# Differential attention: four-slot probability and softmax-statistics buffers, with the transpose, probability copy, value product and output copy each moved one trip later

A Trainium2 kernel in raw Bass, reviewed for correctness before it was run.

## The reference

~~~python
import math
import jax, jax.numpy as jnp
from jax import lax
import numpy as np
D_MODEL = 1024
BATCH = 1
SEQ = 128
DEPTH = 4
DEC_BATCH = 1
DEC_SEQ = 256
PAST_LEN = 128
GRID_W = 64
N_MIXERS = 3
N_A = (DEPTH + 2) // 3
N_B = (DEPTH + 1) // 3
N_C = DEPTH // 3
N_MOD = 9
D_FF = ((8 * D_MODEL // 3 + 127) // 128) * 128
EPS = 1e-6
H_A = D_MODEL // 128
DK_A = 128
DV_A = 128
INNER_A = H_A * DV_A
CONV_K = 5
CHUNK = 64
H_B = D_MODEL // 128
DH_B = 64
Q_BLOCK = 128
ROPE_BASE = 10000.0
POOL_WINDOWS = (2, 4, 8, 16)
POOL_GW = D_MODEL // 4
kernel_name = 'hybrid_diffusion_prefix_trunk_step'
F32 = jnp.float32
def _rms(x, g):
    xf = x.astype(F32)
    y = xf * lax.rsqrt(jnp.mean(xf * xf, axis=-1, keepdims=True) + EPS) * g.astype(F32)
    return y.astype(x.dtype)
def _l2(x):
    xf = x.astype(F32)
    return xf * lax.rsqrt(jnp.sum(xf * xf, axis=-1, keepdims=True) + EPS)
def _modulation(cond, w, b):
    m = jax.nn.silu(cond) @ w + b
    return m.reshape(cond.shape[0], 1, N_MOD, D_MODEL)
def _adanorm(x, g, shift, scale):
    return _rms(x, g) * (1.0 + scale) + shift
def _half_ffn(x, m, j0, g, wg, wu, wd):
    h = _adanorm(x, g, m[:, :, j0], m[:, :, j0 + 1])
    f = (jax.nn.silu(h @ wg) * (h @ wu)) @ wd
    return x + 0.5 * m[:, :, j0 + 2] * f
def _dwconv_centred(x, w):
    k, ch = w.shape
    return lax.conv_general_dilated(x, w[:, None, :].astype(x.dtype), window_strides=(1,),
                                    padding=[(k // 2, k // 2)],
                                    dimension_numbers=('NWC', 'WIO', 'NWC'),
                                    feature_group_count=ch)
def _chunk_gated_delta(q, k, v, g, beta, s0):
    b, l, h, dk = q.shape
    dv = v.shape[-1]
    n = l // CHUNK
    ch = lambda t: t.reshape(b, n, CHUNK, h, t.shape[-1]).transpose(1, 0, 3, 2, 4)
    cg = lambda t: t.reshape(b, n, CHUNK, h).transpose(1, 0, 3, 2)
    q, k, v = ch(q) * (dk ** -0.5), ch(k), ch(v)
    gcum = jnp.cumsum(cg(g), axis=-1)
    beta = cg(beta)
    idx = jnp.arange(CHUNK)
    incl = idx[:, None] >= idx[None, :]
    strict = idx[:, None] > idx[None, :]
    diff = gcum[..., :, None] - gcum[..., None, :]
    decay = jnp.where(incl, jnp.exp(jnp.where(incl, diff, 0.0)), 0.0)
    kb = k * beta[..., None]
    lmat = jnp.where(strict, jnp.einsum('nbhid,nbhjd->nbhij', kb, k) * decay, 0.0)
    amat = lmat + jnp.eye(CHUNK, dtype=F32)
    rhs = jnp.concatenate([v * beta[..., None], kb * jnp.exp(gcum)[..., None]], axis=-1)
    sol = lax.linalg.triangular_solve(amat, rhs, left_side=True, lower=True, unit_diagonal=True)
    u, w = sol[..., :dv], sol[..., dv:]
    attn = jnp.einsum('nbhid,nbhjd->nbhij', q, k) * decay
    qg = q * jnp.exp(gcum)[..., None]
    kd = k * jnp.exp(gcum[..., -1:] - gcum)[..., None]
    glast = jnp.exp(gcum[..., -1])
    def step(s, xs):
        u_i, w_i, attn_i, qg_i, kd_i, gl_i = xs
        v_new = u_i - jnp.einsum('bhcd,bhde->bhce', w_i, s)
        o = jnp.einsum('bhcd,bhde->bhce', qg_i, s) + jnp.einsum('bhij,bhje->bhie', attn_i, v_new)
        s = s * gl_i[..., None, None] + jnp.einsum('bhcd,bhce->bhde', kd_i, v_new)
        return s, o
    s_fin, o = lax.scan(step, s0, (u, w, attn, qg, kd, glast))
    o = o.transpose(1, 0, 3, 2, 4).reshape(b, l, h, dv)
    return o, s_fin
def _gated_deltanet(h, w_in, conv_w, a_log, dt_bias, norm_g, w_out, s0_f, s0_b):
    b, l, _ = h.shape
    proj = h @ w_in
    qkv = jax.nn.silu(_dwconv_centred(proj[..., :3 * INNER_A], conv_w))
    z = proj[..., 3 * INNER_A:4 * INNER_A].reshape(b, l, H_A, DV_A)
    ab = proj[..., 4 * INNER_A:].astype(F32).reshape(b, l, 2, 2, H_A)
    q = _l2(qkv[..., :INNER_A].reshape(b, l, H_A, DK_A))
    k = _l2(qkv[..., INNER_A:2 * INNER_A].reshape(b, l, H_A, DK_A))
    v = qkv[..., 2 * INNER_A:].astype(F32).reshape(b, l, H_A, DV_A)
    g = -jnp.exp(a_log.astype(F32)) * jax.nn.softplus(ab[:, :, :, 0] + dt_bias.astype(F32))
    beta = jax.nn.sigmoid(ab[:, :, :, 1])
    o_f, s_f = _chunk_gated_delta(q, k, v, g[:, :, 0], beta[:, :, 0], s0_f.astype(F32))
    rev = lambda t: jnp.flip(t, axis=1)
    o_b, s_b = _chunk_gated_delta(rev(q), rev(k), rev(v), rev(g[:, :, 1]), rev(beta[:, :, 1]),
                                  s0_b.astype(F32))
    o = o_f + rev(o_b)
    o = _rms(o, norm_g) * jax.nn.silu(z.astype(F32))
    y = o.reshape(b, l, INNER_A).astype(h.dtype) @ w_out
    return y, s_f, s_b
def _rope_1d(x, pos):
    nf = x.shape[-1] // 2
    inv = ROPE_BASE ** (-jnp.arange(nf, dtype=F32) / nf)
    ang = pos.astype(F32)[:, None] * inv
    cos = jnp.cos(ang)[None, :, None, None, :]
    sin = jnp.sin(ang)[None, :, None, None, :]
    xf = x.astype(F32)
    x1, x2 = xf[..., :nf], xf[..., nf:]
    return jnp.concatenate([x1 * cos - x2 * sin, x2 * cos + x1 * sin], axis=-1).astype(x.dtype)
def _axial_rope(x, row, col):
    half = x.shape[-1] // 2
    return jnp.concatenate([_rope_1d(x[..., :half], row), _rope_1d(x[..., half:], col)], axis=-1)
def _diff_qkv(h, w_qkv):
    b, l, _ = h.shape
    qkv = (h @ w_qkv).reshape(b, l, 3, H_B, 2, DH_B)
    return qkv[:, :, 0], qkv[:, :, 1], qkv[:, :, 2].reshape(b, l, H_B, 2 * DH_B)
def _diff_lambda(lam_p, lam_init):
    lp = lam_p.astype(F32)
    return jnp.exp(jnp.sum(lp[0] * lp[1])) - jnp.exp(jnp.sum(lp[2] * lp[3])) + lam_init
def _diff_attend(q, k, v, lam, lam_init, norm_g, w_out):
    b, lq = q.shape[:2]
    nb = lq // Q_BLOCK
    qb = jnp.moveaxis(q.reshape(b, nb, Q_BLOCK, H_B, 2, DH_B), 1, 0)
    scale = DH_B ** -0.5
    def blk(qi):
        s = jnp.einsum('bqhcd,bkhcd->bhcqk', qi, k).astype(F32) * scale
        p = jax.nn.softmax(s, axis=-1)
        a = (p[:, :, 0] - lam * p[:, :, 1]).astype(v.dtype)
        return jnp.einsum('bhqk,bkhe->bqhe', a, v)
    o = lax.map(blk, qb)
    o = jnp.moveaxis(o, 0, 1).reshape(b, lq, H_B, 2 * DH_B)
    o = _rms(o, norm_g) * (1.0 - lam_init)
    return o.reshape(b, lq, H_B * 2 * DH_B) @ w_out
def _pool_mixer(h, w_pool, scale):
    b, l, d = h.shape
    hf = h.astype(F32)
    cs = jnp.concatenate([jnp.zeros((b, 1, d), F32), jnp.cumsum(hf, axis=1)], axis=1)
    t = jnp.arange(l)
    parts = []
    for gi, win in enumerate(POOL_WINDOWS):
        sl = slice(gi * POOL_GW, (gi + 1) * POOL_GW)
        lo = jnp.clip(t - win // 2, 0, l)
        hi = jnp.clip(t + win // 2, 0, l)
        cnt = (hi - lo).astype(F32)[None, :, None]
        csg = cs[:, :, sl]
        parts.append((csg[:, hi] - csg[:, lo]) / cnt - hf[:, :, sl])
    dlt = jnp.stack(parts, axis=2)
    y = jnp.einsum('blgc,gce->blge', dlt, w_pool.astype(F32)).reshape(b, l, d) * scale.astype(F32)
    return y.astype(h.dtype)
def setup_inputs(seed: int = 0) -> dict:
    key = jax.random.key(seed)
    ks = iter(jax.random.split(key, 40))
    D = D_MODEL
    def nrm(shape, s=1.0):
        return jax.random.normal(next(ks), shape, F32) * s
    inp = {}
    inp['x_prompt'] = nrm((BATCH, SEQ, D))
    inp['x_sample'] = nrm((DEC_BATCH, DEC_SEQ, D))
    inp['state_a'] = nrm((DEC_BATCH, N_A, 2, H_A, DK_A, DV_A), 0.1)
    inp['cache_k'] = nrm((DEC_BATCH, N_B, PAST_LEN, H_B, 2 * DH_B))
    inp['cache_v'] = nrm((DEC_BATCH, N_B, PAST_LEN, H_B, 2 * DH_B))
    inp['c'] = nrm((DEC_BATCH, D))
    inp['c_ctx'] = nrm((D,))
    inp['w_mod'] = nrm((DEPTH, D, N_MOD * D), 0.5 * D ** -0.5)
    inp['b_mod'] = nrm((DEPTH, N_MOD * D), 0.01)
    inp['norm_g'] = 1.0 + nrm((DEPTH, 3, D), 0.02)
    inp['ffn_wg'] = nrm((DEPTH, 2, D, D_FF), D ** -0.5)
    inp['ffn_wu'] = nrm((DEPTH, 2, D, D_FF), D ** -0.5)
    inp['ffn_wd'] = nrm((DEPTH, 2, D_FF, D), D_FF ** -0.5)
    inp['a_w_in'] = nrm((N_A, D, 4 * INNER_A + 4 * H_A), D ** -0.5)
    inp['a_conv'] = nrm((N_A, CONV_K, 3 * INNER_A), CONV_K ** -0.5)
    a_val = jax.random.uniform(next(ks), (N_A, 2, H_A), F32, minval=1.0, maxval=16.0)
    inp['a_A_log'] = jnp.log(a_val)
    dt = jnp.exp(jax.random.uniform(next(ks), (N_A, 2, H_A), F32,
                                    minval=math.log(1e-3), maxval=math.log(1e-1)))
    inp['a_dt_bias'] = dt + jnp.log(-jnp.expm1(-dt))
    inp['a_norm_g'] = 1.0 + nrm((N_A, DV_A), 0.02)
    inp['a_w_out'] = nrm((N_A, INNER_A, D), INNER_A ** -0.5)
    inp['b_w_qkv'] = nrm((N_B, D, 3 * H_B * 2 * DH_B), D ** -0.5)
    inp['b_lam'] = nrm((N_B, 4, DH_B), 0.1)
    inp['b_norm_g'] = 1.0 + nrm((N_B, 2 * DH_B), 0.02)
    inp['b_w_out'] = nrm((N_B, H_B * 2 * DH_B, D), (H_B * 2 * DH_B) ** -0.5)
    inp['c_w_pool'] = nrm((N_C, 4, POOL_GW, POOL_GW), POOL_GW ** -0.5)
    inp['c_scale'] = 1.0 + nrm((N_C, D), 0.02)
    inp['final_g'] = 1.0 + nrm((D,), 0.02)
    return inp
def reference(x_prompt, x_sample, state_a, cache_k, cache_v, c, c_ctx, w_mod, b_mod, norm_g,
              ffn_wg, ffn_wu, ffn_wd, a_w_in, a_conv, a_A_log, a_dt_bias, a_norm_g, a_w_out,
              b_w_qkv, b_lam, b_norm_g, b_w_out, c_w_pool, c_scale, final_g):
    bp, lp, _ = x_prompt.shape
    bs, ls, _ = x_sample.shape
    rows = ls // GRID_W
    row_pos = jnp.repeat(jnp.arange(rows), GRID_W)
    col_pos = jnp.tile(jnp.arange(GRID_W), rows)
    xp, xs = x_prompt, x_sample
    new_sa, new_k, new_v = [], [], []
    for i in range(DEPTH):
        kind, slot = i % N_MIXERS, i // N_MIXERS
        mp = _modulation(c_ctx[None, :], w_mod[i], b_mod[i])
        ms = _modulation(c, w_mod[i], b_mod[i])
        xp = _half_ffn(xp, mp, 0, norm_g[i, 0], ffn_wg[i, 0], ffn_wu[i, 0], ffn_wd[i, 0])
        xs = _half_ffn(xs, ms, 0, norm_g[i, 0], ffn_wg[i, 0], ffn_wu[i, 0], ffn_wd[i, 0])
        hp = _adanorm(xp, norm_g[i, 1], mp[:, :, 3], mp[:, :, 4])
        hs = _adanorm(xs, norm_g[i, 1], ms[:, :, 3], ms[:, :, 4])
        if kind == 0:
            wa = (a_w_in[slot], a_conv[slot], a_A_log[slot], a_dt_bias[slot], a_norm_g[slot], a_w_out[slot])
            z0 = jnp.zeros((bp, H_A, DK_A, DV_A), F32)
            yp, s_f, s_b = _gated_deltanet(hp, *wa, z0, z0)
            ys, _, _ = _gated_deltanet(hs, *wa, state_a[:, slot, 0], state_a[:, slot, 1])
            new_sa.append(jnp.stack([s_f, s_b], axis=1))
        elif kind == 1:
            lam_init = 0.8 - 0.6 * math.exp(-0.3 * i)
            lam = _diff_lambda(b_lam[slot], lam_init)
            qp, kp, vp = _diff_qkv(hp, b_w_qkv[slot])
            yp = _diff_attend(qp, kp, vp, lam, lam_init, b_norm_g[slot], b_w_out[slot])
            qs, ks_, vs = _diff_qkv(hs, b_w_qkv[slot])
            qs = _axial_rope(qs, row_pos, col_pos)
            ks_ = _axial_rope(ks_, row_pos, col_pos)
            ck = cache_k[:, slot].reshape(bs, cache_k.shape[2], H_B, 2, DH_B).astype(ks_.dtype)
            k_all = jnp.concatenate([ks_, ck], axis=1)
            v_all = jnp.concatenate([vs, cache_v[:, slot].astype(vs.dtype)], axis=1)
            ys = _diff_attend(qs, k_all, v_all, lam, lam_init, b_norm_g[slot], b_w_out[slot])
            new_k.append(kp.reshape(bp, lp, H_B, 2 * DH_B))
            new_v.append(vp)
        else:
            yp = _pool_mixer(hp, c_w_pool[slot], c_scale[slot])
            ys = _pool_mixer(hs, c_w_pool[slot], c_scale[slot])
        xp = xp + mp[:, :, 5] * yp
        xs = xs + ms[:, :, 5] * ys
        xp = _half_ffn(xp, mp, 6, norm_g[i, 2], ffn_wg[i, 1], ffn_wu[i, 1], ffn_wd[i, 1])
        xs = _half_ffn(xs, ms, 6, norm_g[i, 2], ffn_wg[i, 1], ffn_wu[i, 1], ffn_wd[i, 1])
    y_prompt = _rms(xp, final_g)
    y_sample = _rms(xs, final_g)
    state_a_new = jnp.stack(new_sa, axis=1)
    cache_k_new = jnp.stack(new_k, axis=1)
    cache_v_new = jnp.stack(new_v, axis=1)
    return (y_prompt, y_sample, state_a_new, cache_k_new, cache_v_new)
_drawn_inputs = setup_inputs
def setup_inputs(seed=0):
    import zlib
    import numpy as np
    out = dict(_drawn_inputs(seed))
    spreads = {}
    factors = {'a_norm_g': 8.0, 'b_norm_g': 92.78, 'c_scale': 138.377, 'final_g': 21.105}
    for name, (base, spread) in spreads.items():
        noise = np.random.default_rng([zlib.crc32(name.encode()), seed]).standard_normal(out[name].shape)
        drawn = base * np.exp(spread * noise) if base else spread * noise
        out[name] = __import__('jax').numpy.asarray(drawn.astype(out[name].dtype))
    for name, factor in factors.items():
        out[name] = (out[name] * factor).astype(out[name].dtype)
    return out
~~~

## The kernel before

This version passed the check below.

Parts that the change does not touch are left out, as marked.

~~~python
import math
import numpy as np
import concourse.bass as bass
from concourse import mybir
from concourse.alu_op_type import AluOpType as ALU
F32 = mybir.dt.float32
F32R = mybir.dt.float32r
ACT = mybir.ActivationFunctionType
AX = mybir.AxisListType
P = 128
D = 1024
KT = D // P
DEPTH = 4
TP, TS = 128, 256
T = TP + TS
NT = T // P
D_FF = 2816
FT = D_FF // P
N_MOD = 9
EPS = 1e-6
HEADS = D // P
CONV = 5
PAST = 128
DH = 64
CHANNEL_SPANS = ((0, TP), (TP, T))
PART = KT * P
POOL_WINDOWS = (2, 4, 8, 16)
GROUP = 4
LEVELS = 7
AB = 4 * HEADS
MOD_TILES = 2
MOD_UNITS = N_MOD * KT // MOD_TILES
MOD_PROLOGUE = 3 * KT // MOD_TILES
MOD_PER_FFN = 18
MOD_FIRST, MOD_LAST = 2, 4
assert MOD_PROLOGUE + MOD_FIRST + MOD_PER_FFN + MOD_LAST == MOD_UNITS
COL_NORM_G = 0
COL_MOD_B = COL_NORM_G + DEPTH * 3 * KT
COL_CONV = COL_MOD_B + DEPTH * N_MOD * KT
COL_A_NORM = COL_CONV + 2 * 24 * CONV
COL_B_NORM = COL_A_NORM + 2
COL_C_SCALE = COL_B_NORM + 1
COLS = COL_C_SCALE + KT
ROW_A_LOG, ROW_DT, ROW_LAM, ROWS = 0, 32, 64, 64 + 4 * DH
CONV_PAD = CONV // 2
CONV_W = CONV_PAD + TP + CONV_PAD + TS + CONV_PAD
CONV_OUT = CONV_W - 2 * CONV_PAD
CONV_PARTS = ((0, CONV_OUT // 2), (CONV_OUT // 2, CONV_OUT))
CONV_STEPS = CONV * len(CONV_PARTS)
POOL_PAD = max(POOL_WINDOWS) // 2
POOL_W = POOL_PAD + TP + POOL_PAD + TS + POOL_PAD
POOL_OUT = POOL_W - 2 * POOL_PAD
SCRATCH_W = 392
LAM_INIT = 0.8 - 0.6 * math.exp(-0.3)
AT_NEG_MAX, AT_SUM, AT_RECIP, AT_SCALED, AT_LAM, AT_NEG_LAM, AT_NORM = 16, 20, 24, 28, 30, 32, 33
def weight_phases():
    mixers = (("a_in", 11, 3), ("a_out", 3, 2)), (("b_in", 8, 3), ("b_out", 3, 2)), (("c_in", 1, 2),)
    out = []
    for layer in range(DEPTH):
        out.append(("ffn", FT, 3, 2 * layer))
        out += [(name, units, last, layer) for name, units, last in mixers[layer % 3]]
        out.append(("ffn", FT, 3, 2 * layer + 1))
    return out
class Phase:
    def __init__(self, name, units, last_parts, index, before):
        self.name, self.units, self.last_parts, self.index = name, units, last_parts, index
        self.n0 = before.n0 + before.units if before else 0
        self.parts0 = before.parts0 + 3 * before.units - (3 - before.last_parts) if before else 0
        self.missing0 = 3 * self.n0 - self.parts0
class Unit:
    def __init__(self, phase, k, body=0):
        n = phase.n0 + k
        self.phase, self.k = phase, k
        self.n = n + 2 * body
        self.slot = n % 2
        self.landed = 16 * (n // 2 + body + 1)
        self.local = k + 2 * body
# ... lines 78 to 85 left out
def build(nc, inp, out, stages=3 * DEPTH):
# ... lines 87 to 139 left out
    NORMS = stages
# ... lines 141 to 162 left out
    gate_bc = place("gate_bc", [P, 2, D])
    ident = place("ident", [P, P])
    ones = place("ones", [P, P])
    tri = place("tri", [P, 2, P])
# ... lines 167 to 177 left out
    dn_small = place("dn_small", [P, 12, NT, 2, HEADS])
    at_small = place("at_small", [P, 64])
    lam_prod = place("lam_prod", [P, 2, DH])
    region_w = top[0]
    split_hi = place("split_hi", [P, 2, 3, PART], F32R)
    split_lo = place("split_lo", [P, 2, 3, PART], F32R)
    region_r = top[0]
    KB = 1024
    scratch = place("scratch", [P, 4, SCRATCH_W], at=region_r + 48 * KB)
    diag = place("diag", [P, 2, KT, P], at=region_r)
    res_tmp = place("res_tmp", [P, 3, 512], at=region_r + 12 * KB)
    xhat = place("xhat", [P, NT, D], at=region_r + 24 * KB)
    silu_g = place("silu_g", [P, 2, T], at=region_r + 36 * KB)
    hidden = place("hidden", [P, 2, T], at=region_r + 39 * KB)
    hid_hi = place("hid_hi", [P, 2, T], F32R, at=region_r + 42 * KB)
    hid_lo = place("hid_lo", [P, 2, T], F32R, at=region_r + 45 * KB)
    final_row = place("final_row", [P, D], at=region_r)
    mod_junk = place("mod_junk", [P, D], at=region_r + 8 * KB)
    mod_prod = place("mod_prod", [P, 2, D], at=region_r + 24 * KB)
    mod_at = [region_w + 8 * KB * i for i in range(6)] + [region_a + 8 * KB * i for i in range(4)]
    mod_first = [place(f"mod_first{i}", [P, MOD_TILES, D], at=at) for i, at in enumerate(mod_at)]
    level_mask = place("level_mask", [P, 2, LEVELS, P], at=region_m + 8 * KB)
    qkvz = place("qkvz", [P, 4 * HEADS, T], at=region_r)
    dn_o = place("dn_o", [P, NT, HEADS, P], at=region_r + 24 * KB)
    dn_k = place("dn_k", [P, NT, HEADS, P], at=region_a)
    dn_v = place("dn_v", [P, NT, HEADS, P], at=region_a + 12 * KB)
    state = place("state", [P, 2, HEADS, P], at=region_w)
    work = [[place(f"work_{d}_{i}", [P, GROUP, P], at=region_w + (8 + 20 * d + 2 * i) * KB) for i in range(10)]
            for d in range(2)]
    sq_tmp = place("sq_tmp", [P, NT, HEADS, P], at=region_r + 12 * KB)
    at_q = place("at_q", [P, NT, D], at=region_r)
    at_k = place("at_k", [P, NT, D], at=region_r + 12 * KB)
    at_v = place("at_v", [P, NT, D], at=region_r + 24 * KB)
    past_k = place("past_k", [P, D], at=region_r + 36 * KB)
    past_v = place("past_v", [P, D], at=region_r + 40 * KB)
    at_o = place("at_o", [P, NT, HEADS, P], at=region_r)
    rope_a = place("rope_a", [P, D], at=region_r + 44 * KB)
    rope_b = place("rope_b", [P, D], at=region_r + 48 * KB)
    qT = place("qT", [P, HEADS, T], at=region_w)
    kT = place("kT", [P, HEADS, T + PAST], at=region_w + 12 * KB)
    prob = place("prob", [P, 2, 2, T], at=region_w + 28 * KB)
    probT = place("probT", [P, 2, T], at=region_w + 34 * KB)
    hpad = place("hpad", [P, KT, POOL_W], at=region_r)
    pool_tmp = place("pool_tmp", [P, 3, POOL_W], at=region_r + 14 * KB)
    inv_count = place("inv_count", [P, 4, POOL_OUT], at=region_r + 36 * KB)
    ps = [nc.alloc_psum_tensor(f"bank{i}", [P, 512], F32) for i in range(8)]
    BANK_GATE, BANK_UP = 6, 7
    NORM_BANK = (6, 7, 4, 5, 0, 1, 2, 3)
    PROJ_BANK = (6, 7, 5)
    sem = nc.alloc_semaphore
    consts_in = sem("consts_in")
    x_in = sem("x_in")
    cond_in, cond_ready = sem("cond_in"), sem("cond_ready")
    pool_init = sem("pool_init")
    raw_landed = [sem(f"raw_landed{i}") for i in range(2)]
    hi_ready, lo_ready = sem("hi_ready"), sem("lo_ready")
    part_done = [sem(f"part_done{q}") for q in range(3)]
    mod_landed = [sem(f"mod_landed{i}") for i in range(2)]
    mod_first_landed = [sem(f"mod_first_landed{i}") for i in range(len(mod_first))]
    mod_first_sum = {e: sem(f"mod_first_{e}") for e in ("dve", "mult", "act")}
    mod_sum = {e: sem(f"mod_{e}") for e in ("dve", "mult", "act")}
    mask_in = sem("mask_in")
    scale_ready, diag_ready = sem("scale_ready"), sem("diag_ready")
# ... lines 241 to 262 left out
    score_done, max_done, exp_done, prob_done = (sem(s) for s in ("score_done", "max_done", "exp_done", "prob_done"))
    pT_done, pT_copied, ao_done, ao_copied = (sem(s) for s in ("pT_done", "pT_copied", "ao_done", "ao_copied"))
    hpad_zero, hpad_ready, count_in = sem("hpad_zero"), sem("hpad_ready"), sem("count_in")
    CONSTS = 5
# ... lines 267 to 285 left out
    def mod_dve(eng, weights, landed, count, m, layer, unit):
        eng.wait_ge(landed, count)
        for i, (t, c) in enumerate(((0, 0), (1, 0), (0, 1)) if in_prologue(m) else ((0, 0), (1, 0))):
            if not (isinstance(m, int) and m == 0 and i == 0):
                eng.wait_ge(*mod_count("dve", m, i))
            eng.scalar_tensor_tensor(mod_junk[:], weights[:, t], 1.0, cond[:, c], ALU.mult, ALU.mult,
                                     accum_out=mod_column(layer, unit, t, c)).then_inc(mod_count("dve", m, 1)[0], 1)
    def mod_pool(eng, weights, landed, count, m):
        eng.wait_ge(landed, count)
# ... lines 295 to 304 left out
    def mod_act(eng, m, layer, unit):
        for i, t in enumerate((1,) if in_prologue(m) else (0, 1)):
            eng.wait_ge(*mod_count("mult", m, i + 1))
            buf = mod_prod[:, m % 2 if in_prologue(m) else i]
            eng.activation(buf, buf, ACT.Copy, accum_out=mod_column(layer, unit, t, 1)).then_inc(mod_count("act", m, 1)[0], 1)
    def mod_before(r):
        ffns = 2 * (r // 3) + (r % 3 + 1) // 2
# ... lines 312 to 317 left out
    class Steps:
        def __init__(self, eng, s):
            self.eng, self.s, self.n = eng, s, 0
        def settle(self, ins):
            self.n += 1
            ins.then_inc(self.s, 1)
            self.eng.wait_ge(self.s, self.n)
    PAIRS = [((0, 0), 0), ((0, 0), 1), ((1, 2), 0), ((1, 2), 1), ((2, 1), 0), ((2, 1), 1)]
    (W_Y, W_E, W_A, W_ATT, W_T, W_U, W_VB, W_VN, W_MASK) = range(9)
    PM_D, PM_KK, PM_KQ, N_PM = 1, 2, 3, 3
# ... lines 328 to 332 left out
    DV_KS, DV_R, DV_QS, DV_VS, DV_O, DV_STATE = 15, 16, 17, 18, 19, 20
    dv_y = lambda lev: 2 * lev + 1
    dv_t = lambda lev: 2 * lev + 2
    AC_VN = 8
    ac_u = lambda lev: lev + 1
    PO_VB, PO_STATE = 3, 9
    po_m = lambda lev: lev + 1 if lev < 2 else lev + 2
    N_MM, N_DV, N_AC, N_PO = 25, 20, 8, 9
    SM_X, SM_G, SM_GC, SM_TOTAL, SM_EG, SM_GLAST, SM_EKD, SM_BEG, SM_BETA, SM_B, SM_ABS = range(11)
# ... lines 342 to 355 left out
    def _(sp):
        def load_unit(unit):
# ... lines 358 to 377 left out
            else:
                src = inp["c_w"]
            sp.dma_start(dst, src).then_inc(raw_landed[unit.slot], 16)
        def load_mod(m, slot, layer, unit):
            sp.wait_ge(*mod_count("dve", m - 1))
            sp.wait_ge(*mod_count("mult", m - 1))
            src = inp["mod_w"][layer, bass.ds(unit, 1)].rearrange("u p c -> (u p) c")
            sp.dma_start(mod_raw[:, slot].rearrange("p t c -> p (t c)"), src).then_inc(mod_landed[slot], 16)
        sp.dma_start(cond[:].rearrange("p c k -> p (c k)"), inp["cond"].to_broadcast([P, 2 * D])).then_inc(cond_in, 16)
        for m in range(MOD_PROLOGUE):
# ... lines 388 to 436 left out
    def _(pool):
        steps = Steps(pool, pool_seq)
        stores = [0]
        pool.dma_start(cols[:], inp["cols"]).then_inc(consts_in, 16)
        pool.dma_start(ident[:], inp["ident"]).then_inc(consts_in, 16)
        for t in range(NT):
            src = inp["x_prompt"] if t == 0 else inp["x_sample"][(t - 1) * P:t * P]
# ... lines 444 to 561 left out
    def _(act):
        steps = Steps(act, act_seq)
        def round_part(unit, q):
            if q >= unit.parts:
                return
            if q == 0:
                act.wait_ge(raw_landed[unit.slot], unit.landed)
            if not unit.first_two:
                which, count = release(unit, q)
                act.wait_ge(part_done[which], count)
            w = unit.width(q)
            act.activation(split_hi[:, unit.slot, q, 0:w], raw[:, unit.slot, q, 0:w], ACT.Copy).then_inc(hi_ready, 1)
        def round_unit(unit):
            for q in range(3):
# ... lines 576 to 583 left out
        def norm(r, to_pad=False):
            act.wait_ge(*mod_count("act", mod_before(r)))
            for t in range(NT):
                if r == 0:
                    act.wait_ge(x_in, 16 * NT)
                else:
                    act.wait_ge(res_pool, NT * (r - 1) + t + 1)
                    act.wait_ge(res_dve, NT * (r - 1) + t + 1)
                act.activation(xhat[:, t], x[:, t], ACT.Square, accum_out=sumsq[:, t:t + 1]).then_inc(sumsq_ready, 1)
            if r == NORMS:
                return
# ... lines 595 to 638 left out
        def proj_a(ph):
# ... lines 640 to 672 left out
            for k in range(8, ph.units):
                unit = Unit(ph, k)
                nxt = Unit(ph, k + 1) if k + 1 < ph.units else None
                for q in range(3):
# ... lines 677 to 683 left out
                    for e in (2 * (i - 24), 2 * (i - 24) + 1):
# ... lines 685 to 687 left out
                        row = scratch[:, 2 + e % 2, 0:T]
                        steps.settle(act.activation(row, ps[e % 2][:, 0:T], ACT.Ln, bias=bias_eps[:, 0:1]))
                        act.activation(row, row, ACT.Exp, scale=-0.5).then_inc(r_ready, 1)
            def turned_values(heads):
                for h in heads:
# ... lines 693 to 696 left out
            flat = lambda i: dn_small[:, i].rearrange("p c d h -> p (c d h)")
            steps.settle(act.activation(flat(SM_ABS), flat(SM_ABS), ACT.Exp, scale=-1.0))
            act.activation(flat(SM_B), flat(SM_B), ACT.Exp, scale=-1.0)
            act.activation(at_small[:, 0:16], rows[:, ROW_A_LOG + 16 * a:ROW_A_LOG + 16 * a + 16], ACT.Exp)
            act.activation(flat(SM_ABS), flat(SM_ABS), ACT.Ln, bias=ones[:, 0:1]).then_inc(ab_exp, 1)
            turned_values(range(HEADS // 2, HEADS))
            act.wait_ge(decay_in, a + 1)
            act.activation(flat(SM_EG), flat(SM_GC), ACT.Exp)
            act.activation(flat(SM_GLAST), flat(SM_TOTAL), ACT.Exp)
            act.activation(flat(SM_EKD), flat(SM_EKD), ACT.Exp).then_inc(decay_out, 1)
        def delta_net(layer):
            a = layer // 3
            def prepare(pair):
                for d in range(2):
                    e = work[d][W_Y][:]
                    act.wait_ge(pre_dve[d], N_PV * (6 * a + pair) + PV_MIN)
                    act.activation(e, e, ACT.Exp).then_inc(pre_act[d], 1)
            prepare(0)
            for pair in range(len(PAIRS)):
# ... lines 716 to 730 left out
        def tail(layer, kind, out_ph):
# ... lines 732 to 736 left out
            for h in range(HEADS):
# ... lines 738 to 740 left out
                else:
                    act.wait_ge(otr_ready, HEADS * m + h + 1)
                    if h >= 4:
                        act.wait_ge(oT_ready, oT_base(layer) + h - 3)
                    act.activation(row, ps[6 + h % 2][:, 0:T], ACT.Copy, scale=at_small[:, AT_NORM:AT_NORM + 1]).then_inc(on_ready, 1)
                    act.wait_ge(on_ready, HEADS * layer + h + 1)
                act.activation(xT_hi[:, h], row, ACT.Copy).then_inc(ohi_ready, 1)
# ... lines 748 to 752 left out
        def attention(ph):
            act.wait_ge(lam_ready, 1)
            lam = at_small[:, AT_LAM:AT_LAM + 2]
            act.activation(lam, lam, ACT.Exp).then_inc(lam_exp, 1)
            dests = (at_q, at_k, at_v)
            for k in range(ph.units):
                unit = Unit(ph, k)
                for t in range(NT):
                    if k + 1 < ph.units:
                        round_part(Unit(ph, k + 1), t)
                    act.wait_ge(part_done[t], done(unit, t))
                    lo, end = 3 * P * k, 3 * P * (k + 1)
                    start = lo
                    while start < end:
                        stop = min(end, (start // D + 1) * D)
                        ins = act.activation(dests[start // D][:, t, start % D:start % D + stop - start],
                                             ps[PROJ_BANK[t]][:, start - lo:stop - lo], ACT.Copy)
                        start = stop
                    ins.then_inc(qkv_copied, 1)
            for h in range(HEADS):
                act.wait_ge(head_tr, 2 * h + 1)
                act.activation(qT[:, h], ps[h % 2][:, 0:T], ACT.Copy, scale=DH ** -0.5).then_inc(q_head, 1)
            items = NT * HEADS
            for i in range(items + 1):
                if i < items:
                    par, keys = i % 2, P if i % NT == 0 else T
                    act.wait_ge(max_done, i + 1)
                    if i >= 2:
                        act.wait_ge(pT_done, i - 1)
                    for c in range(2):
                        m = at_small[:, AT_NEG_MAX + 2 * par + c:AT_NEG_MAX + 2 * par + c + 1]
                        total = at_small[:, AT_SUM + 2 * par + c:AT_SUM + 2 * par + c + 1]
                        ins = act.activation(prob[:, par, c, 0:keys], ps[4 * par + c][:, 0:keys], ACT.Exp, bias=m, accum_out=total)
                    ins.then_inc(exp_done, 1)
                if i >= 1:
                    j = i - 1
                    par, keys = j % 2, P if j % NT == 0 else T
                    act.wait_ge(pT_done, j + 1)
                    if j >= 2:
                        act.wait_ge(ao_done, j - 1)
                    act.activation(probT[:, par, 0:keys], ps[4 * par + 2][:, 0:keys], ACT.Copy).then_inc(pT_copied, 1)
            act.wait_ge(ao_done, items)
            act.wait_ge(ao_copied, items)
            act.wait_ge(prob_done, items)
            act.wait_ge(cache_out, 32)
        def pooling(ph):
            round_unit(following(Unit(ph, 0)))
            layer = ph.index
            for k in range(KT):
                act.wait_ge(on_ready, KT * layer + k + 1)
                act.activation(xT_hi[:, k], scratch[:, k % 4, 0:T], ACT.Copy).then_inc(ohi_ready, 1)
        for r in range(NORMS):
            phs = by_stage[r]
            kind = phs[0].name[0]
            norm(r, to_pad=kind == "c")
            if kind == "f":
                ffn(phs[0])
# ... lines 810 to 820 left out
    def _(dve):
        steps = Steps(dve, dve_seq)
        def rest_part(unit, q):
            if q >= unit.parts:
                return
            w = unit.width(q)
            dve.wait_ge(hi_ready, unit.split_count(q))
            dve.tensor_tensor(split_lo[:, unit.slot, q, 0:w], raw[:, unit.slot, q, 0:w],
                              f32(split_hi[:, unit.slot, q, 0:w]), ALU.subtract).then_inc(lo_ready, 1)
        def rest_unit(unit):
            for q in range(3):
                rest_part(unit, q)
        def vectors(r):
# ... lines 834 to 838 left out
            b = cols[:, b0:b0 + 3 * KT].rearrange("p (k o) -> p k o", o=1).to_broadcast([P, 3 * KT, 2])
            steps.settle(dve.tensor_tensor(v, v, b, ALU.add))
        def gates(r):
            vectors(r)
            par, v0 = vec_of(r)
            gate = modv[:, par, v0 + 2 * KT:v0 + 3 * KT]
            if r % 3 != 1:
                steps.settle(dve.tensor_scalar(gate_col[:], gate, 0.5, None, ALU.mult))
            elif r == 7:
                cs = cols[:, COL_C_SCALE:COL_C_SCALE + KT].rearrange("p (k o) -> p k o", o=1).to_broadcast([P, KT, 2])
                steps.settle(dve.tensor_tensor(gate_col[:], gate, cs, ALU.mult))
            else:
                steps.settle(dve.tensor_copy(gate_col[:], gate))
            if r:
                dve.wait_ge(gate_mm, 4 * r)
            for c in range(2):
                i = ident[:].rearrange("p (o c) -> p o c", o=1).to_broadcast([P, KT, P])
                dve.tensor_tensor(diag[:, c], i, gate_col[:, :, c:c + 1].to_broadcast([P, KT, P]),
                                  ALU.mult).then_inc(diag_ready, 1)
        def scales(r):
            par, v0 = vec_of(r)
            steps.settle(dve.tensor_scalar(scale_col[:], modv[:, par, v0 + KT:v0 + 2 * KT], 1.0, None, ALU.add))
            g = cols[:, COL_NORM_G + KT * r:COL_NORM_G + KT * (r + 1)].rearrange("p (k o) -> p k o", o=1)
            dve.tensor_tensor(scale_col[:], scale_col[:], g.to_broadcast([P, KT, 2]), ALU.mult).then_inc(scale_ready, 1)
        def norm(r, to_pad=False):
# ... lines 864 to 868 left out
            for k in range(KT):
                dve.wait_ge(xn_ready, xT_base(r) + k + 1)
                row = scratch[:, k % 4, 0:T]
                steps.settle(dve.tensor_copy(xT_hi[:, k], row))
                dve.tensor_tensor(xT_lo[:, k], row, f32(xT_hi[:, k]), ALU.subtract).then_inc(xT_ready, 1)
        def ffn(ph, r):
            f = ph.index
            s0 = FT * f
            def body(b, first, last):
                if last and r + 1 < NORMS:
                    gates(r + 1)
                for u in range(2):
# ... lines 881 to 894 left out
                    if nxt:
                        rest_part(nxt, 2)
                    for step, m, slot, landed, layer in mod_steps(f, b, first, last):
                        if step == u:
                            mod_dve(dve, mod_raw[:, slot], mod_landed[slot], landed, m, layer, m - MOD_UNITS * layer)
            bodies(dve, FT // 2, body)
        def residual(r, last_unit):
# ... lines 902 to 999 left out
        def delta_net(layer):
# ... lines 1001 to 1032 left out
            for pair, (chunks, quad) in enumerate(PAIRS):
# ... lines 1034 to 1039 left out
                for lev in range(LEVELS):
# ... lines 1041 to 1045 left out
                    for d in range(2):
                        w = work[d]
                        if lev == 0:
                            own(d, dv_y(0))
                            on(d, dve.tensor_tensor(w[W_T][:], per_head(ident[:]), w[W_Y][:], ALU.subtract))
                        else:
                            mm(d, mm_z(lev))
# ... lines 1053 to 1117 left out
            if nxt:
                rest_unit(nxt)
        def attention(ph):
            lam_rows = rows[:, ROW_LAM:ROW_LAM + 4 * DH].rearrange("p (a b c) -> p a b c", a=2, b=2)
            steps.settle(dve.tensor_tensor(lam_prod[:], lam_rows[:, :, 0], lam_rows[:, :, 1], ALU.mult))
            dve.tensor_reduce(at_small[:, AT_LAM:AT_LAM + 2], lam_prod[:], AX.X, ALU.add).then_inc(lam_ready, 1)
            dve.wait_ge(lam_exp, 1)
            neg_lam = at_small[:, AT_NEG_LAM:AT_NEG_LAM + 1]
            steps.settle(dve.tensor_tensor(neg_lam, at_small[:, AT_LAM + 1:AT_LAM + 2], at_small[:, AT_LAM:AT_LAM + 1], ALU.subtract))
            steps.settle(dve.tensor_scalar(neg_lam, neg_lam, -LAM_INIT, None, ALU.add))
            steps.settle(dve.tensor_scalar(at_small[:, AT_NORM:AT_NORM + 1], cols[:, COL_B_NORM:COL_B_NORM + 1],
                                           1.0 - LAM_INIT, None, ALU.mult))
            for k in range(ph.units):
                if k + 1 < ph.units:
                    rest_unit(Unit(ph, k + 1))
                if k == 5:
                    rotate()
            for h in range(HEADS):
                dve.wait_ge(head_tr, 2 * h + 2)
                dve.tensor_copy(kT[:, h], ps[2 + h % 2][:]).then_inc(k_head, 1)
            items = NT * HEADS
            for i in range(items + 2):
                if i < items:
                    par, keys = i % 2, P if i % NT == 0 else T
                    dve.wait_ge(score_done, i + 1)
                    for c in range(2):
                        m = at_small[:, AT_NEG_MAX + 2 * par + c:AT_NEG_MAX + 2 * par + c + 1]
                        ins = dve.tensor_reduce(m, ps[4 * par + c][:, 0:keys], AX.X, ALU.max, negate=True)
                    ins.then_inc(max_done, 1)
                if 1 <= i <= items:
                    j = i - 1
                    par, keys = j % 2, P if j % NT == 0 else T
                    dve.wait_ge(exp_done, j + 1)
                    recip = at_small[:, AT_RECIP + 2 * par:AT_RECIP + 2 * par + 2]
                    second = at_small[:, AT_SCALED + par:AT_SCALED + par + 1]
                    steps.settle(dve.reciprocal(recip, at_small[:, AT_SUM + 2 * par:AT_SUM + 2 * par + 2]))
                    dve.tensor_scalar(second, recip[:, 1:2], neg_lam, None, ALU.mult)
                    p0, p1 = prob[:, par, 0, 0:keys], prob[:, par, 1, 0:keys]
                    steps.settle(dve.tensor_scalar(p0, p0, recip[:, 0:1], None, ALU.mult))
                    dve.scalar_tensor_tensor(p0, p1, second, p0, ALU.mult, ALU.add).then_inc(prob_done, 1)
                if i >= 2:
                    j = i - 2
                    dve.wait_ge(ao_done, j + 1)
                    dve.tensor_copy(at_o[:, j % NT, j // NT], ps[4 * (j % 2) + 3][:, 0:P]).then_inc(ao_copied, 1)
        def rotate():
            dve.wait_ge(qkv_copied, 6 * NT)
            groups = D // DH
            for t in range(1, NT):
                cos = rope_tab[:, t - 1, 0:1].to_broadcast([P, groups, DH])
                sin = rope_tab[:, t - 1, 1].rearrange("p (o b i f) -> p o b i f", o=1, b=2, i=2)
                for v in (at_q, at_k):
                    x3 = v[:, t].rearrange("p (g c) -> p g c", g=groups)
                    x4 = v[:, t].rearrange("p (g b i f) -> p g b i f", b=2, i=2, f=DH // 4)
                    r4 = rope_b[:].rearrange("p (g b i f) -> p g b i f", b=2, i=2, f=DH // 4)
                    dve.tensor_tensor(rope_a[:].rearrange("p (g c) -> p g c", g=groups), x3, cos, ALU.mult)
                    for i in range(2):
                        s4 = sin[:, :, :, i].to_broadcast([P, groups, 2, DH // 4])
                        ins = dve.tensor_tensor(r4[:, :, :, i], x4[:, :, :, 1 - i], s4, ALU.mult)
                    steps.settle(ins)
                    dve.tensor_tensor(v[:, t], rope_a[:], rope_b[:], ALU.add).then_inc(roped, 1)
                    dve.wait_ge(roped, 2 * (t - 1) + (1 if v is at_q else 2))
        def pooling(ph):
            layer = ph.index
# ... lines 1181 to 1185 left out
            for k in range(KT):
                dve.wait_ge(hpad_ready, k + 1)
                a, b = pool_tmp[:, 0], pool_tmp[:, 1]
                steps.settle(dve.tensor_tensor(a[:, 1:POOL_W], hpad[:, k, 0:POOL_W - 1], hpad[:, k, 1:POOL_W], ALU.add))
                reach = 1
                for _ in range(k // 2):
                    lo, hi = 2 * reach, POOL_W - 2 * reach
                    steps.settle(dve.tensor_tensor(b[:, lo:hi], a[:, lo - reach:hi - reach], a[:, lo + reach:hi + reach], ALU.add))
                    a, b = b, a
                    reach *= 2
                mean = pool_tmp[:, 2, 0:POOL_OUT]
                steps.settle(dve.tensor_tensor(mean, a[:, POOL_PAD:POOL_PAD + POOL_OUT], inv_count[:, k // 2], ALU.mult))
                for c, (lo, hi) in enumerate(CHANNEL_SPANS):
                    gap = POOL_PAD * c
# ... lines 1200 to 1234 left out
        for t in range(NT):
            steps.settle(dve.tensor_scalar(xhat[:, t], x[:, t], rstd[:, t:t + 1], None, ALU.mult))
            dve.tensor_tensor(xhat[:, t], xhat[:, t], final_row[:], ALU.mult).then_inc(y_ready, 1)
    @block.tensor
    def _(pe):
# ... lines 1240 to 1245 left out
        def norm(r):
# ... lines 1247 to 1252 left out
            for t in range(NT):
                pe.wait_ge(xhat_ready, NT * r + t + 1)
                for k in range(KT):
                    if t == 0 and k == 4:
                        pe.wait_ge(gate_ready, 4 * r + 4)
                    ins = pe.transpose(ps[NORM_BANK[k]][:, t * P:(t + 1) * P], xhat[:, t, k * P:(k + 1) * P], ident[:])
                    if t == NT - 1:
                        ins.then_inc(tr_ready, 1)
        def ffn(ph):
# ... lines 1262 to 1264 left out
            def down(unit, par, count, first, last):
                pe.wait_ge(hid_done, count)
                for t in range(NT):
                    for half in range(2):
                        c = slice(512 * half, 512 * half + 512)
                        tok = slice(t * P, (t + 1) * P)
                        ins = three(ps[2 * t + half][:], split_hi[:, unit.slot, 2, c], split_lo[:, unit.slot, 2, c],
                                    hid_hi[:, par, tok], hid_lo[:, par, tok], first, last, weights_stationary=False)
                    if last and t < NT - 1:
# ... lines 1274 to 1462 left out
        def tail(layer, out_ph, o):
            m = tail_index(layer)
            pe.wait_ge(ohat_ready, NT * m + NT)
            def turn(h):
                if h >= 2:
                    pe.wait_ge(on_ready, HEADS * layer + h - 1)
                for t in range(NT):
                    ins = pe.transpose(ps[6 + h % 2][:, t * P:(t + 1) * P], o[:, t, h], ident[:])
                ins.then_inc(otr_ready, 1)
            turn(0)
            turn(1)
            for k in range(HEADS):
# ... lines 1475 to 1477 left out
                for t in range(NT):
                    tok = slice(t * P, (t + 1) * P)
                    for half in range(2):
                        c = slice(512 * half, 512 * half + 512)
                        ins = three(ps[2 * t + half][:], split_hi[:, unit.slot, q, c], split_lo[:, unit.slot, q, c],
                                    xT_hi[:, k, tok], xT_lo[:, k, tok], k == 0, k == HEADS - 1, weights_stationary=False)
                    if k == HEADS - 1 and t < NT - 1:
# ... lines 1485 to 1488 left out
        def attention(ph):
            xb = xT_base(3 * ph.index + 1)
            for k in range(ph.units):
                unit = Unit(ph, k)
                pe.wait_ge(lo_ready, unit.split_count(2))
                for t in range(NT):
# ... lines 1495 to 1497 left out
                    for kk in range(KT):
                        if k == 0 and t == 0:
                            pe.wait_ge(xT_ready, xb + kk + 1)
                        c = slice(kk * P, (kk + 1) * P)
                        ins = three(ps[PROJ_BANK[t]][:, 0:T].rearrange("p (q c) -> p q c", q=3), split_hi[:, unit.slot, :, c],
                                    split_lo[:, unit.slot, :, c], xT_hi[:, kk, tok], xT_lo[:, kk, tok],
                                    kk == 0, kk == KT - 1, weights_stationary=False)
                    ins.then_inc(part_done[t], 1)
            pe.wait_ge(roped, 4)
            pe.wait_ge(past_in, 32)
            for h in range(HEADS):
                c = slice(h * P, (h + 1) * P)
                if h >= 2:
                    pe.wait_ge(q_head, h - 1)
                    pe.wait_ge(k_head, h - 1)
                for t in range(NT):
                    ins = pe.transpose(ps[h % 2][:, t * P:(t + 1) * P], at_q[:, t, c], ident[:])
                ins.then_inc(head_tr, 1)
                for t in range(NT + 1):
                    src = at_k[:, t, c] if t < NT else past_k[:, c]
                    ins = pe.transpose(ps[2 + h % 2][:, t * P:(t + 1) * P], src, ident[:])
                ins.then_inc(head_tr, 1)
            pe.wait_ge(q_head, HEADS)
            pe.wait_ge(k_head, HEADS)
            items = NT * HEADS
            for i in range(items + 2):
                if i < items:
                    h, t, par = i // NT, i % NT, i % 2
                    if i >= 2:
                        pe.wait_ge(exp_done, i - 1)
                    keys = slice(0, P) if t == 0 else slice(P, T + PAST)
                    n = keys.stop - keys.start
                    for c in range(2):
                        half = slice(DH * c, DH * c + DH)
                        ins = pe.matmul(ps[4 * par + c][:, 0:n], qT[half, h, t * P:(t + 1) * P], kT[half, h, keys], start=True, stop=True)
                    ins.then_inc(score_done, 1)
                if 1 <= i <= items:
                    j = i - 1
                    par, tiles = j % 2, 1 if j % NT == 0 else NT
                    pe.wait_ge(prob_done, j + 1)
                    if j >= 2:
                        pe.wait_ge(pT_copied, j - 1)
                    for b in range(tiles):
                        ins = pe.transpose(ps[4 * par + 2][:, b * P:(b + 1) * P], prob[:, par, 0, b * P:(b + 1) * P], ident[:])
                    ins.then_inc(pT_done, 1)
                if i >= 2:
                    j = i - 2
                    h, t, par = j // NT, j % NT, j % 2
                    pe.wait_ge(pT_copied, j + 1)
                    if j >= 2:
                        pe.wait_ge(ao_copied, j - 1)
                    c = slice(h * P, (h + 1) * P)
                    values = [at_v[:, 0, c]] if t == 0 else [at_v[:, 1, c], at_v[:, 2, c], past_v[:, c]]
                    for b, v in enumerate(values):
                        ins = pe.matmul(ps[4 * par + 3][:, 0:P], probT[:, par, b * P:(b + 1) * P], v, start=b == 0, stop=b == len(values) - 1)
                    ins.then_inc(ao_done, 1)
        def pooling(ph):
            pe.wait_ge(hpad_ready, KT)
            unit = Unit(ph, 0)
            for g in range(4):
                q, side = g // 2, g % 2
                pe.wait_ge(lo_ready, unit.split_count(q))
                pe.wait_ge(oT_ready, oT_base(ph.index) + 2 * g + 2)
                for t in range(NT):
                    tok = slice(t * P, (t + 1) * P)
                    for kk in range(2):
                        c = slice(512 * side + 256 * kk, 512 * side + 256 * kk + 256)
                        ins = three(ps[2 * t + q][:, 256 * side:256 * side + 256], split_hi[:, unit.slot, q, c],
                                    split_lo[:, unit.slot, q, c], xT_hi[:, 2 * g + kk, tok], xT_lo[:, 2 * g + kk, tok],
                                    kk == 0, kk == 1, weights_stationary=False)
                if side:
# ... lines 1569 to 1587 left out
def shape_constants():
# ... lines 1589 to 1610 left out
    f = np.ascontiguousarray
    return {"ident": np.eye(P, dtype=np.float32), "tri": f(tri), "level_mask": f(level_mask), "rope_tab": f(rope),
            "inv_count": f(counts.reshape(1, 4 * POOL_OUT))}
def lay_out(a):
    f = np.ascontiguousarray
    a = {k: np.asarray(v) for k, v in a.items()}
    z = shape_constants()
    by_tile = lambda w, n: w.reshape(KT, P, n, P).transpose(2, 1, 0, 3).reshape(n, P, PART)
# ... lines 1619 to 1649 left out
OUTS = (("y_prompt", (TP, D)), ("y_sample", (TS, D)), ("state", (2, 2, HEADS, P, P)), ("cache_k", (TP, D)), ("cache_v", (TP, D)))
def program(nc, arrays, stages=3 * DEPTH):
    inp = {n: nc.dram_tensor(n, list(v.shape), F32, kind="ExternalInput").ap() for n, v in arrays.items()}
    out = {n: nc.dram_tensor("out_" + n, list(s), F32, kind="ExternalOutput").ap() for n, s in OUTS}
# ... lines 1654 to 1665 left out
~~~

## The change

The per-head attention loop is pipelined more deeply, so that TensorE no longer waits on a softmax that has only just begun. Probabilities, row maxima, sums, reciprocals and scaled factors rotate through `PROBS = 4` slots in place of two. The transposes of an item now run two trips after its scores and the value product three trips after. PSUM banks keep their two-way rotation, and `probT` moves up to make room for the larger `prob`.

~~~diff
--- before.py
+++ after.py
@@ -51,9 +51,10 @@
 POOL_W = POOL_PAD + TP + POOL_PAD + TS + POOL_PAD
 POOL_OUT = POOL_W - 2 * POOL_PAD
 SCRATCH_W = 392
 LAM_INIT = 0.8 - 0.6 * math.exp(-0.3)
-AT_NEG_MAX, AT_SUM, AT_RECIP, AT_SCALED, AT_LAM, AT_NEG_LAM, AT_NORM = 16, 20, 24, 28, 30, 32, 33
+PROBS = 4
+AT_NEG_MAX, AT_SUM, AT_RECIP, AT_SCALED, AT_LAM, AT_NEG_LAM, AT_NORM = 16, 24, 32, 40, 44, 46, 47
 def weight_phases():
     mixers = (("a_in", 11, 3), ("a_out", 3, 2)), (("b_in", 8, 3), ("b_out", 3, 2)), (("c_in", 1, 2),)
     out = []
     for layer in range(DEPTH):
@@ -214,10 +215,10 @@
     rope_a = place("rope_a", [P, D], at=region_r + 44 * KB)
     rope_b = place("rope_b", [P, D], at=region_r + 48 * KB)
     qT = place("qT", [P, HEADS, T], at=region_w)
     kT = place("kT", [P, HEADS, T + PAST], at=region_w + 12 * KB)
-    prob = place("prob", [P, 2, 2, T], at=region_w + 28 * KB)
-    probT = place("probT", [P, 2, T], at=region_w + 34 * KB)
+    prob = place("prob", [P, PROBS, 2, T], at=region_w + 28 * KB)
+    probT = place("probT", [P, 2, T], at=region_w + 40 * KB)
     hpad = place("hpad", [P, KT, POOL_W], at=region_r)
     pool_tmp = place("pool_tmp", [P, 3, POOL_W], at=region_r + 14 * KB)
     inv_count = place("inv_count", [P, 4, POOL_OUT], at=region_r + 36 * KB)
     ps = [nc.alloc_psum_tensor(f"bank{i}", [P, 512], F32) for i in range(8)]
@@ -772,21 +773,21 @@
             for h in range(HEADS):
                 act.wait_ge(head_tr, 2 * h + 1)
                 act.activation(qT[:, h], ps[h % 2][:, 0:T], ACT.Copy, scale=DH ** -0.5).then_inc(q_head, 1)
             items = NT * HEADS
-            for i in range(items + 1):
+            for i in range(items + 2):
                 if i < items:
-                    par, keys = i % 2, P if i % NT == 0 else T
+                    par, slot, keys = i % 2, i % PROBS, P if i % NT == 0 else T
                     act.wait_ge(max_done, i + 1)
-                    if i >= 2:
-                        act.wait_ge(pT_done, i - 1)
+                    if i >= PROBS:
+                        act.wait_ge(pT_done, i - PROBS + 1)
                     for c in range(2):
-                        m = at_small[:, AT_NEG_MAX + 2 * par + c:AT_NEG_MAX + 2 * par + c + 1]
-                        total = at_small[:, AT_SUM + 2 * par + c:AT_SUM + 2 * par + c + 1]
-                        ins = act.activation(prob[:, par, c, 0:keys], ps[4 * par + c][:, 0:keys], ACT.Exp, bias=m, accum_out=total)
+                        m = at_small[:, AT_NEG_MAX + 2 * slot + c:AT_NEG_MAX + 2 * slot + c + 1]
+                        total = at_small[:, AT_SUM + 2 * slot + c:AT_SUM + 2 * slot + c + 1]
+                        ins = act.activation(prob[:, slot, c, 0:keys], ps[4 * par + c][:, 0:keys], ACT.Exp, bias=m, accum_out=total)
                     ins.then_inc(exp_done, 1)
-                if i >= 1:
-                    j = i - 1
+                if i >= 2:
+                    j = i - 2
                     par, keys = j % 2, P if j % NT == 0 else T
                     act.wait_ge(pT_done, j + 1)
                     if j >= 2:
                         act.wait_ge(ao_done, j - 1)
@@ -1135,29 +1136,29 @@
             for h in range(HEADS):
                 dve.wait_ge(head_tr, 2 * h + 2)
                 dve.tensor_copy(kT[:, h], ps[2 + h % 2][:]).then_inc(k_head, 1)
             items = NT * HEADS
-            for i in range(items + 2):
+            for i in range(items + 3):
                 if i < items:
-                    par, keys = i % 2, P if i % NT == 0 else T
+                    par, slot, keys = i % 2, i % PROBS, P if i % NT == 0 else T
                     dve.wait_ge(score_done, i + 1)
                     for c in range(2):
-                        m = at_small[:, AT_NEG_MAX + 2 * par + c:AT_NEG_MAX + 2 * par + c + 1]
+                        m = at_small[:, AT_NEG_MAX + 2 * slot + c:AT_NEG_MAX + 2 * slot + c + 1]
                         ins = dve.tensor_reduce(m, ps[4 * par + c][:, 0:keys], AX.X, ALU.max, negate=True)
                     ins.then_inc(max_done, 1)
                 if 1 <= i <= items:
                     j = i - 1
-                    par, keys = j % 2, P if j % NT == 0 else T
+                    slot, keys = j % PROBS, P if j % NT == 0 else T
                     dve.wait_ge(exp_done, j + 1)
-                    recip = at_small[:, AT_RECIP + 2 * par:AT_RECIP + 2 * par + 2]
-                    second = at_small[:, AT_SCALED + par:AT_SCALED + par + 1]
-                    steps.settle(dve.reciprocal(recip, at_small[:, AT_SUM + 2 * par:AT_SUM + 2 * par + 2]))
+                    recip = at_small[:, AT_RECIP + 2 * slot:AT_RECIP + 2 * slot + 2]
+                    second = at_small[:, AT_SCALED + slot:AT_SCALED + slot + 1]
+                    steps.settle(dve.reciprocal(recip, at_small[:, AT_SUM + 2 * slot:AT_SUM + 2 * slot + 2]))
                     dve.tensor_scalar(second, recip[:, 1:2], neg_lam, None, ALU.mult)
-                    p0, p1 = prob[:, par, 0, 0:keys], prob[:, par, 1, 0:keys]
+                    p0, p1 = prob[:, slot, 0, 0:keys], prob[:, slot, 1, 0:keys]
                     steps.settle(dve.tensor_scalar(p0, p0, recip[:, 0:1], None, ALU.mult))
                     dve.scalar_tensor_tensor(p0, p1, second, p0, ALU.mult, ALU.add).then_inc(prob_done, 1)
-                if i >= 2:
-                    j = i - 2
+                if i >= 3:
+                    j = i - 3
                     dve.wait_ge(ao_done, j + 1)
                     dve.tensor_copy(at_o[:, j % NT, j // NT], ps[4 * (j % 2) + 3][:, 0:P]).then_inc(ao_copied, 1)
         def rotate():
             dve.wait_ge(qkv_copied, 6 * NT)
@@ -1519,9 +1520,9 @@
                 ins.then_inc(head_tr, 1)
             pe.wait_ge(q_head, HEADS)
             pe.wait_ge(k_head, HEADS)
             items = NT * HEADS
-            for i in range(items + 2):
+            for i in range(items + 3):
                 if i < items:
                     h, t, par = i // NT, i % NT, i % 2
                     if i >= 2:
                         pe.wait_ge(exp_done, i - 1)
@@ -1530,19 +1531,19 @@
                     for c in range(2):
                         half = slice(DH * c, DH * c + DH)
                         ins = pe.matmul(ps[4 * par + c][:, 0:n], qT[half, h, t * P:(t + 1) * P], kT[half, h, keys], start=True, stop=True)
                     ins.then_inc(score_done, 1)
-                if 1 <= i <= items:
-                    j = i - 1
+                if 2 <= i < items + 2:
+                    j = i - 2
                     par, tiles = j % 2, 1 if j % NT == 0 else NT
                     pe.wait_ge(prob_done, j + 1)
                     if j >= 2:
                         pe.wait_ge(pT_copied, j - 1)
                     for b in range(tiles):
-                        ins = pe.transpose(ps[4 * par + 2][:, b * P:(b + 1) * P], prob[:, par, 0, b * P:(b + 1) * P], ident[:])
+                        ins = pe.transpose(ps[4 * par + 2][:, b * P:(b + 1) * P], prob[:, j % PROBS, 0, b * P:(b + 1) * P], ident[:])
                     ins.then_inc(pT_done, 1)
-                if i >= 2:
-                    j = i - 2
+                if i >= 3:
+                    j = i - 3
                     h, t, par = j // NT, j % NT, j % 2
                     pe.wait_ge(pT_copied, j + 1)
                     if j >= 2:
                         pe.wait_ge(ao_copied, j - 1)
~~~

## The check

The check is the build for the chip, then a run in the instruction-level simulator with its race detector on. The run must end, and the outputs must be finite and agree with the reference within bounds. The ways it can end:

A. it passes
B. a data race: two accesses to the same memory (SBUF, PSUM or DRAM) that nothing orders, a PSUM bank conflict among them
C. a semaphore race: a wait that different increments can meet, or an increment or clear that is not ordered with a wait and can change what the wait sees
D. deadlock or hang: instructions wait on each other for ever, whether the build finds the cycle, the simulator stops, or the run times out
E. NaN or inf turns up in an output or on the way
F. wrong values: finite, but they differ from the reference by more than the check allows
G. a read of memory that was never written or still holds another tile's data, or an access out of bounds
H. the build refuses the kernel: no space, an operand or instruction that the hardware rules do not allow, or a check of the builder such as low-precision accumulation
I. the chip stops the program with an error

## The review, before the run

Notation, for item j: S scores (PE), M max (DVE), E exp (ACT), N normalise (DVE), T transpose (PE), C copy to `probT` (ACT), A value product (PE), O copy to `at_o` (DVE). There are 24 items.

**Trip ranges.**
- PE runs 27 trips. `2 <= i < items + 2` gives T 0..23, and `i >= 3` gives A 0..23.
- ACT runs 26 trips. `i >= 2` gives C 0..23.
- DVE runs 27 trips. N covers 0..23, and `i >= 3` gives O 0..23.
- Every semaphore still ends at 24, so ACT's closing waits on `ao_done`, `ao_copied` and `prob_done` can be met.

**Deadlock.** Order the work of trip i as S_i, M_i, E_i, N_{i-1}, T_{i-2}, C_{i-2}, A_{i-3}, O_{i-3}.
- S_i needs E_{i-2}.
- E_i needs M_i and T_{i-4}, and follows C_{i-3} on its own engine.
- T_{i-2} needs N_{i-2} and C_{i-4}.
- C_{i-2} needs T_{i-2} and A_{i-4}.
- A_{i-3} needs C_{i-3} and O_{i-5}.
- M_i follows O_{i-4} on DVE.

Every edge points backwards in this order, so there is no cycle. The fill also works: S2 needs only E0, and T0 needs N0, which sits behind M1.

**`prob` slots.** E_i overwrites slot i%4 after `act.wait_ge(pT_done, i - PROBS + 1)`. At i=4 that is `pT_done >= 1`, so T_0 is done. T_0 waited `prob_done`, so N_0's reads of both halves are done too. T reads `prob[:, j % PROBS, 0, ...]`, the slot that E and N used.

**Statistics.**
- M_i rewrites NEG_MAX slot i%4, last read by E_{i-4}. `score_done` for i implies `exp_done >= i-1`, which covers it.
- E_i rewrites SUM, read by N_{i-4}; the `pT_done` wait covers this through `prob_done`.
- RECIP and SCALED stay on DVE, with the same `settle` calls.
- The columns are 16–23, 24–31, 32–39, 40–43, 44–45, 46 and 47. They are disjoint and inside `[P, 64]`, and the `0:16` range used by the delta-net layers is untouched.

**PSUM.**
- Banks still follow parity. `par` is i%2 for S, M and E, and j%2 for T, C, A and O.
- Score banks: S_i waits `exp_done, i - 1`.
- Bank 4·par+2: T_j waits `pT_copied, j - 1`.
- Bank 4·par+3: A_j waits `ao_copied, j - 1`.
- First use of banks 0–3 follows the `q_head` and `k_head` waits. ACT's last projection copies from banks 5–7 precede its `q_head` increments in program order.

**`probT`.** It keeps two slots. C_j waits `ao_done, j - 1`, so A_{j-2} has finished reading.

**Placement.** This deserves the least trust.
- `prob` is 4·2·384·4 bytes = 12 KiB, at 28–40 KiB of `region_w`. `probT` is 3 KiB, at 40–43 KiB.
- `kT` ends at 28 KiB and `region_r` begins at 48 KiB, so nothing live in attention overlaps.
- The bytes alias `split_lo`, which starts at 24 KiB. They now reach slot 1 part 1, which the old layout did not touch.
- On the way in, E_0 follows M_0 and S_0, and S_0 is behind every projection matmul on PE.
- On the way out, attention rounds only `Unit(ph, k + 1)` with `k + 1 < ph.units`, so no output weight is split early.
- Later `split_lo` writes wait `hi_ready`. ACT raises it for those units only after its closing waits.
- The other users of these bytes, `work` and `mod_first`, belong to delta-net layers and the prologue.

**Shapes and initialisation.** Items with t=0 write and read 128 columns and the rest 384. `tiles`, `keys` and `values` agree, so stale slot columns are never read.

**Numerics.** The operations and operands per item are unchanged.

**Residual risk.** A left-out line might use `at_small` columns 34–47 by literal number. Every visible use goes through the named constants or `0:16`.

Chances: A 94%, B 2%, C 0.5%, D 1%, E 0.5%, F 1%, G 0.5%, H 0.4%, I 0.1%.

Forecast: A

## The result

The version passed the check.

## Which parts matter

Each of these was run through the same check:

- the change without its part at lines 218 to 219 (from `prob = place("prob", [P, 2, 2, T], at=region_w + 28 * KB)`) of the kernel before: was refused by the build ("IndexError: index 2 for dimension 1 is out of range [0, 2) for [128, 2, 2, 384]. Note bass does not support negative indexing. /   line 1655, in program: build(nc, inp, out, stages) /   line 562, in build: @block.scalar")
- the change without its part at lines 776 to 1144 (from `for i in range(items + 1):`) of the kernel before: read memory that it had not written, or went out of bounds ("RuntimeError: Attempt to read data for sbuf tensor at_small_70 (id: 27) accessed memory that's uninitialized")

## Why

The change makes two separate moves that have to agree across engines. Probabilities and softmax statistics rotate through four slots, and the transpose, copy, value product and output copy each run one trip later. Below, j is an item number from 0 to 23.

**Storage.** `prob` becomes `[P, PROBS, 2, T]`, which is 4·2·384·4 bytes = 12 KiB, at 28 to 40 KiB of `region_w`. `probT` moves to `region_w + 40 * KB` and ends at 43 KiB, below `region_r` at 48 KiB. With both placements left out, the build refused index 2 on `[128, 2, 2, 384]`, so slot 2 really is addressed. If only the move of `probT` were dropped, 34 to 37 KiB would be both `probT` and slot 2 of `prob`, with indices that still fit (not run).

**Slots agree between engines.** ACT writes sums at `AT_SUM + 2 * slot`, and DVE reads them at the same columns. The second run put back ACT's old loop and the first lines of DVE's loop, while the later DVE lines kept `slot = j % PROBS`.

In that mixture ACT writes sums only to the columns for parity 0 and 1. DVE's normalisation of item 2, in its trip 3, reads columns 28 and 29. No visible line writes them, which fits the uninitialised read of `at_small`. On PE the transpose takes `prob[:, j % PROBS, 0, ...]`; with `par` it would read slot 0 for item 2 (not run).

**Reuse of a `prob` slot.** The exponentials of item i overwrite what item i-4 left. The new guard is `act.wait_ge(pT_done, i - PROBS + 1)`, which at i=4 asks for 1. ACT's own previous trip already asked for more: in trip 3 its copy has j=1 and waits `pT_done` for 2. Each transpose follows its item's `prob_done`, so DVE's reads of both halves and of the sums are over too.

**Row maxima.** DVE rewrites slot i%4 after `score_done` for item i. PE raised that only after `exp_done` reached i-1, so the exponentials of item i-4 have read their bias.

**PSUM and `probT`.** These still have two buffers, chosen by the item's parity, and each reuse has a wait at distance two: `exp_done, i - 1`, `pT_copied, j - 1`, `ao_copied, j - 1` and `ao_done, j - 1`. The moved stages stay right because the parity is computed from j after j is shifted.

**Trip counts.** PE runs 27 trips. `2 <= i < items + 2` gives transposes 0 to 23, and `i >= 3` gives value products 0 to 23. Without the upper bound, trip 26 would wait for `prob_done` 25, which never comes (not run). ACT's 26 trips copy items 0 to 23; with one fewer, PE's last value product would wait for `pT_copied` 24 for ever (not run). DVE's 27 trips copy outputs 0 to 23, so ACT's closing wait for 24 is met.

**No cycle.** In the order that the review gives for the work of one trip, each wait and each engine's own sequence points backwards.

**Not settled.** The runs do not try the guard, the move of `probT`, or PE's trip shift one at a time. The second run mixes ACT and DVE lines, so it shows that the two must agree, not which line is needed. By the count above three slots would also be ordered (not run). Nothing shown measures speed.

## On a chip

The factor `second` is written by a DVE instruction with no increment and read two DVE instructions later as a per-partition scalar, with the settled scaling of `p0` between; the Trainium skill's "VectorE: DVE Perf Modes" reports that one intervening DVE instruction removed the stale read it measured, but this kernel was not run on a chip. The skill's "ScalarE: Activation LUTs" gives a measured `exp` error of up to 165 ULP, and nothing shown says whether the simulator models it.

## The review in hindsight

The forecast was right. What decided it was following each item number through every engine rather than each trip number: "Banks still follow parity. `par` is i%2 for S, M and E, and j%2 for T, C, A and O", together with the check that T reads "the slot that E and N used". The second run broke that same agreement and failed.

Counting trip ranges to 24 and ordering one trip's steps closed the hang. Naming placement as the least trusted place was sound: nothing in the code's indices would show an overlap of `prob` and `probT`.

The slot argument rested on the new `pT_done` guard at i=4. That is correct, though the review's own note that E_i "follows C_{i-3}" already gave the stronger bound, so the guard was not the line holding the slot. This does not change the verdict.

## What to carry to other kernels

When a pipeline gets more slots, check that every engine that touches an item derives the slot from the item number with the same modulus; here engines left on different moduli read columns that were never written. Check that the allocation grew with the modulus, and move any neighbour at a fixed address that the larger buffer now overlaps while both are live. When a stage is moved by a trip, recount the loop length and both bounds on each engine, and recompute buffer parity from the shifted item.
